# A change to a kernel

A Trainium2 kernel in raw Bass. Each change is traced through the code before it is run; then its result is given, and at the end why.

## The inputs

From the reference program:

~~~python
D_MODEL = 1024
BATCH = 1
SEQ = 1024
DEPTH = 1
DEC_BATCH = 8
DEC_SEQ = 16
PAST_LEN = 512
CHUNK = 64
HEAD_DIM = 64
A_HEADS = 8
A_KV_HEADS = 2
A_GROUP = A_HEADS // A_KV_HEADS
WINDOW = 128
WINDOW_CHUNKS = WINDOW // CHUNK
B_HEADS = 4
B_VDIM = 2 * HEAD_DIM
N_MEM = 256
X_HEADS = 4
X_HEAD_DIM = D_MODEL // X_HEADS
D_FF = 4 * D_MODEL
ROPE_THETA = 10000.0
EPS = 1e-6
Q_BLOCK = 128
A_Q = A_HEADS * HEAD_DIM
A_KV = A_KV_HEADS * HEAD_DIM
B_QK = B_HEADS * 2 * HEAD_DIM
B_V = B_HEADS * B_VDIM
D_IN = A_Q + 2 * A_KV + 2 * B_QK + B_V
D_MIX = A_Q + B_V
kernel_name = "hybrid_swa_sink_diffattn_stream_step"
_drawn_inputs = setup_inputs
def setup_inputs(seed: int = 0) -> dict:
    key = jax.random.key(seed)
    ks = jax.random.split(key, 32)
    f32 = jnp.float32
    nrm = lambda k, shape, scale: jax.random.normal(k, shape, f32) * scale
    gain = lambda k, shape: 1.0 + 0.02 * jax.random.normal(k, shape, f32)
    return {
        "x_prompt": nrm(ks[0], (BATCH, SEQ, D_MODEL), 1.0),
        "x_sample": nrm(ks[1], (DEC_BATCH, DEC_SEQ, D_MODEL), 1.0),
        "cache_swa_k": nrm(ks[2], (DEPTH, DEC_BATCH, WINDOW, A_KV_HEADS, HEAD_DIM), 1.0),
        "cache_swa_v": nrm(ks[3], (DEPTH, DEC_BATCH, WINDOW, A_KV_HEADS, HEAD_DIM), 1.0),
        "cache_diff_k": nrm(ks[4], (DEPTH, DEC_BATCH, PAST_LEN, B_HEADS, 2, HEAD_DIM), 1.0),
        "cache_diff_v": nrm(ks[5], (DEPTH, DEC_BATCH, PAST_LEN, B_HEADS, B_VDIM), 1.0),
        "cache_mem_k": nrm(ks[6], (DEPTH, DEC_BATCH, N_MEM, X_HEADS, X_HEAD_DIM), 1.0),
        "cache_mem_v": nrm(ks[7], (DEPTH, DEC_BATCH, N_MEM, X_HEADS, X_HEAD_DIM), 1.0),
        "mem_prompt": nrm(ks[8], (BATCH, N_MEM, D_MODEL), 1.0),
        "g_attn": gain(ks[9], (DEPTH, D_MODEL)),
        "w_in": nrm(ks[10], (DEPTH, D_MODEL, D_IN), D_MODEL ** -0.5),
        "a_sinks": nrm(ks[11], (DEPTH, A_HEADS), 1.0),
        "lam_q1": nrm(ks[12], (DEPTH, HEAD_DIM), 0.1),
        "lam_k1": nrm(ks[13], (DEPTH, HEAD_DIM), 0.1),
        "lam_q2": nrm(ks[14], (DEPTH, HEAD_DIM), 0.1),
        "lam_k2": nrm(ks[15], (DEPTH, HEAD_DIM), 0.1),
        "g_subln": gain(ks[16], (DEPTH, B_VDIM)),
        "w_out": nrm(ks[17], (DEPTH, D_MIX, D_MODEL), D_MIX ** -0.5),
        "g_mem": gain(ks[18], (DEPTH, D_MODEL)),
        "w_xkv": nrm(ks[19], (DEPTH, D_MODEL, 2 * D_MODEL), D_MODEL ** -0.5),
        "g_cross": gain(ks[20], (DEPTH, D_MODEL)),
        "w_xq": nrm(ks[21], (DEPTH, D_MODEL, D_MODEL), D_MODEL ** -0.5),
        "w_xo": nrm(ks[22], (DEPTH, D_MODEL, D_MODEL), D_MODEL ** -0.5),
        "g_mlp": gain(ks[23], (DEPTH, D_MODEL)),
        "w_up": nrm(ks[24], (DEPTH, D_MODEL, D_FF), D_MODEL ** -0.5),
        "w_down": nrm(ks[25], (DEPTH, D_FF, D_MODEL), D_FF ** -0.5),
        "g_final": gain(ks[26], (D_MODEL,)),
    }
def setup_inputs(seed=0):
    import zlib
    import numpy as np
    out = dict(_drawn_inputs(seed))
    spreads = {}
    factors = {'g_attn': 2.848,
     'a_sinks': 8.0,
     'lam_q2': 8.0,
     'g_subln': 5.172,
     'g_mem': 2.902,
     'g_cross': 8.0,
     'g_mlp': 3.461,
     'g_final': 2.788}
    for name, (base, spread) in spreads.items():
        noise = np.random.default_rng([zlib.crc32(name.encode()), seed]).standard_normal(out[name].shape)
        drawn = base * np.exp(spread * noise) if base else spread * noise
        out[name] = __import__('jax').numpy.asarray(drawn.astype(out[name].dtype))
    for name, factor in factors.items():
        out[name] = (out[name] * factor).astype(out[name].dtype)
    return out
~~~

## The kernel

This version passes the check below. Parts that the changes do not touch are left out, as marked.

~~~python
from contextlib import ExitStack
import concourse.bass as bass
from concourse import mybir
F32 = mybir.dt.float32
F32R = mybir.dt.float32r
ALU = mybir.AluOpType
ACT = mybir.ActivationFunctionType
AX = mybir.AxisListType
P = 128
D = 1024
KD = D // P
SEQ, DECB, DECS = 1024, 8, 16
PT = SEQ // P
TT = PT + 1
TOK = TT * P
# ... lines 16 to 19 left out
UC = 256
UE = KD * UC
DFF = 4 * D
GF = 2
NG = DFF // (GF * P)
# ... lines 25 to 44 left out
I_X = I_D2 + len(HEADS_2)
# ... lines 46 to 135 left out
def build(nc, a, o):
    ctx = ExitStack()
    with ctx:
# ... lines 139 to 155 left out
        def sem(name):
            return ctx.enter_context(nc.semaphore(name))
# ... lines 158 to 177 left out
        rstd = sb("rstd", [P, 40])
# ... lines 179 to 265 left out
        banks = ctx.enter_context(nc.psum_tensor("banks", [P, 8 * 512], F32))
        ps = [banks[:, 512 * i:512 * i + 512] for i in range(8)]
# ... lines 268 to 281 left out
        s_gain = sem("s_gain")
        s_sq = sem("s_sq")
        s_var = sem("s_var")
        s_rstd = sem("s_rstd")
# ... lines 286 to 353 left out
        s_relu = sem("s_relu")
        s_square = sem("s_square")
# ... lines 356 to 361 left out
        s_hhi = sem("s_hhi")
        s_hlo = sem("s_hlo")
        s_pv = sem("s_pv")
        s_pa = sem("s_pa")
# ... lines 366 to 372 stand in the diff
        U_IN, U_KV, U_OUT, U_XQ, U_XO, U_MLP = 0, 9, 17, 21, 25, 29
        units = ([cols(a["w_in"][0], c) for c in UNIT_ORDER] + [cols(a["w_xkv"][0], c) for c in range(8)]
                 + [cols(a[w][0], c) for w in ("w_out", "w_xq", "w_xo") for c in range(4)])
        assert len(units) == U_MLP
        Q_IN, Q_XQ = 0, Q_OUT + 4 * TT
        Q_XO = Q_XQ + 24
        Q_END = Q_XO + 4 * TT
# ... lines 380 to 385 stand in the diff
            return u % 2
        def wview(buf, u):
            return buf[:, wslot(u), :].rearrange("p (k n) -> p k n", k=KD)
# ... lines 389 to 412 left out
        def bank_of(q):
            if Q_BESIDE <= q < Q_OUT:
                return ps[beside_bank(q)][:, 0:UC]
            return ps[q % 4][:, 0:UC]
        def roped_turn(q):
            u, t = divmod(q - Q_IN, TT)
            return 8 * (u - 1) + t if u in (1, 2) and t < PT else None
        def roped_out(n):
            return ps[4 + n % 4][:, 0:2 * P].rearrange("p (h t) -> p h t", h=2)
        def roped_sets(n):
            slot = 2 if n < PT else 0
            cs = slice((n % PT) * P, (n % PT + 1) * P)
# ... lines 425 to 440 left out
        def stores(q):
# ... lines 442 to 445 left out
            if q >= Q_KV:
                c, t = divmod(q - Q_KV, MT)
                dst = mem_k if c < 4 else mem_v
                return [(dst[t * P:(t + 1) * P, (c % 4) * UC:(c % 4 + 1) * UC], slice(0, UC))]
# ... lines 450 to 467 left out
            dst = p_dst[rows] if t < PT else s_dst
# ... lines 469 to 499 left out
        def scores_before(i, j):
            first = I_X if i >= I_X else 0
            return max((H_AT[m] + k + 1 for m in range(first, i) for k in range(HALVES[STEPS[m][0]])
# ... lines 503 to 509 left out
        def prepared_on(i, j):
            on = [n for n, (m, _, b) in enumerate(PREP_LIST) if I_D2 <= m < i < I_X and b in score_banks(i, j)]
# ... lines 512 to 533 left out
        def out_bank(i):
            if i >= I_X:
                return ps[6 + i % 2]
            return ps[6][:, 0:256]
        def sample_columns(xt, pair):
            return xt[:, :, SEQ + 32 * pair:SEQ + 32 * pair + 32].rearrange("p (h b) t -> p b h t", b=2)
        def turned_back(i):
            return out_bank(i)[:, 0:256].rearrange("p (b h t) -> p b h t", b=2, h=4)
        PHASES = ((None, 0, I_X), (-2, I_X, I_END))
        U_VEC, U_ACT, U_SS, U_HID = 19, 12, 12, 7
# ... lines 544 to 549 stand in the diff
            view = buf.rearrange("p f (q r t) -> p f q r t", q=2, r=2)
            return {"a11": view[:, 0, :, 0, :], "s3": view[:, 0, :, 1, :], "a12": view[:, 1, :, 0, :],
                    "a22": view[:, 1, :, 1, :], "s1": tail[:, 0], "s2": tail[:, 1], "s4": tail[:, 2]}
        end_hi, end_lo = (x[:, 0, 0:1024].rearrange("p (f n) -> p f n", f=2) for x in (xt_hi, xt_lo))
        end_s_hi, end_s_lo = (x[:, 1, 0:768].rearrange("p (m q t) -> p m q t", m=3, q=2) for x in (xt_hi, xt_lo))
        HID = (hid_at(hid_hi, hs_hi), hid_at(hid_lo, hs_lo))
        HID_END = (hid_at(end_hi, end_s_hi), hid_at(end_lo, end_s_lo))
        DOWN = tuple({"b11": d[:, 0, :], "t2": d[:, 1, :], "b21": d[:, 2, :], "b22": d[:, 3, :],
                      "t1": e[:, 0, :], "t3": e[:, 1, :], "t4": e[:, 2, :]}
# ... lines 559 to 561 left out
        def _(sp):
# ... lines 563 to 571 left out
            def load_gain(name):
                g = a[name] if name == "g_final" else a[name][0]
                sp.dma_start(gain[:, :], g.partition_broadcast(P)).then_inc(s_gain, 16)
            def x_tile(t):
                return x_prompt[t * P:(t + 1) * P, :] if t < PT else x_sample
            def load_constants():
                sp.dma_start(pick[:, :], a["c_pick"]).then_inc(s_const, 16)
                sp.dma_start(side[:, :], a["c_side"]).then_inc(s_const, 16)
                for n, name in enumerate(("lam_q1", "lam_k1", "lam_q2", "lam_k2")):
# ... lines 581 to 623 left out
            def load_head_queries_keys(hd):
# ... lines 625 to 629 left out
                for dst, src in ((head_q, q_diff_d[0:SEQ, cs]), (head_k, dk_p[:, cs])):
                    sp.dma_start(dst, src.rearrange("(t p) n -> p t n", p=P)).then_inc(s_head_in[hd % 2], 16)
# ... lines 632 to 638 left out
            sp.wait_ge(s_av, PT)
# ... lines 640 to 728 left out
            sp.wait_ge(s_xs, norm_no(F_N3))
# ... lines 730 to 785 left out
            with sp.Fori(0, NG - 2) as i:
                sp.wait_ge(s_uplo, i * 2 + 2)
                load_up(i + 2)
                sp.wait_ge(s_downlo, i * 2 + 3)
# ... lines 790 to 799 stand in the diff
        def _(pool):
            pool.memset(mhalf[:, :], -0.5).then_inc(s_mhalf, 1)
            pool.wait_ge(s_mhalf, 1)
            def rsqrt(f):
                n = norm_no(f)
                pool.wait_ge(s_sq, n + 1)
                pool.tensor_scalar(rstd[:, n:n + 1], sumsq[:, n:n + 1], 1.0 / D, EPS, ALU.mult, ALU.add).then_inc(s_var, 1)
                pool.wait_ge(s_var, n + 1)
                pool.tensor_tensor(rstd[:, n:n + 1], rstd[:, n:n + 1], mhalf[:, 0:1], ALU.pow).then_inc(s_rstd, 1)
            def store(q):
                pool.wait_ge(s_evac, q + 1)
                src = stage if q < Q_XQ else qx_stage
                for dst, part in stores(q):
                    staged = src[:, q % 4, part]
                    if len(dst.shape) == 3 and dst.shape[0] == P:
                        staged = staged.rearrange("p (g d) -> p g d", d=HD)
                    pool.dma_start(dst, staged).then_inc(s_store[q % 4], 16)
            for t in range(TT):
                rsqrt(F_N1 + t)
# ... lines 819 to 822 left out
            for dst, src in ((sk_s, "cache_swa_k"), (sv_s, "cache_swa_v")):
                old = a[src].rearrange("l b s h d -> (l b) s (h d)")
                pool.dma_start(dst[:, 0:P - DECS, :], old[:, DECS:P, :]).then_inc(s_cache, 16)
            def rsqrt_mem():
                cs = slice(mem_no(0), mem_no(MT))
                pool.wait_ge(s_msq, MT)
                pool.tensor_scalar(rstd[:, cs], sumsq[:, cs], 1.0 / D, EPS, ALU.mult, ALU.add).then_inc(s_mvar, 1)
                pool.wait_ge(s_mvar, 1)
                pool.tensor_tensor(rstd[:, cs], rstd[:, cs], mhalf[:, 0:MT], ALU.pow).then_inc(s_mrstd, 1)
            def head_scale(i):
# ... lines 833 to 835 left out
                pool.tensor_scalar(ovar[:, k, 0:1], osum[:, k, 0:1], 1.0 / P, EPS, ALU.mult, ALU.add).then_inc(s_ovar, 1)
# ... lines 837 to 839 left out
                pool.tensor_tensor(oscale[:, k:k + 1], orstd[:, k, 0:1], rden[:, k, 0:1], ALU.mult).then_inc(s_oscale, 1)
            def store_heads(i):
                kind, x, y = STEPS[i]
                k = slot_of(i)
                if kind == "swa":
                    pool.wait_ge(s_out, i + 1)
                    dst = mix_d[x * P:(x + 1) * P, 0:512].rearrange("p (v j d) -> p v j d", v=2, j=2)[:, :, y, :]
                    pool.dma_start(dst, ostage[:, k, :].rearrange("p (v d) -> p v d", v=2)).then_inc(s_ostore[k], 16)
                    return
                pool.wait_ge(s_ofin, DIFF_NO[i] + 1)
                dst = mix_d[y * P:(y + 1) * P, 512 + x * P:512 + (x + 1) * P]
                pool.dma_start(dst, ostage[:, k, 0:dst.shape[1]]).then_inc(s_ostore[k], 16)
# ... lines 852 to 867 left out
            pool.tensor_scalar(ovar8[:, :], osum8[:, :], 1.0 / P, EPS, ALU.mult, ALU.add).then_inc(s_mix8v, 1)
# ... lines 869 to 873 left out
            for hd in range(4):
                dst = mix_d[SEQ:TOK, 512 + hd * P:512 + (hd + 1) * P].rearrange("(h b q) d -> h q b d", h=2, q=DECS)
                for n in range(2):
                    pool.dma_start(dst[n], o8_rows[n][32 * hd:32 * hd + DECS]).then_inc(s_mix8d, 16)
            for t in range(TT):
                rsqrt(F_N2 + t)
            for q in range(Q_XQ, Q_XO):
                store(q)
            for t in range(TT):
                rsqrt(F_N3 + t)
            def add_copied(g, n, t):
                pool.wait_ge(s_copied, g * U_ACT + (n + 1))
                dst = h[:, t, 0:512]
                pool.tensor_tensor(dst, dst, added[:, n % 2, :], ALU.add).then_inc(s_padd, 1)
            def add_phase(g, phase):
                t = 4 * phase
                for n, tile in enumerate((t, t + 2, t, t + 1, t + 2, t + 3)):
                    if n >= 2:
                        pool.wait_ge(s_padd, g * U_ACT + (6 * phase + n))
                    add_copied(g, 6 * phase + n, tile)
# ... lines 894 to 905 stand in the diff
        @block.scalar
        def _(act):
            def copy(out, in_, **kw):
                return nc.scalar.activation(out, in_, ACT.Copy, **kw)
            def split_hi(u):
# ... lines 911 to 913 left out
                copy(w_hi[:, wslot(u), :], w_raw[:, u % 2, :]).then_inc(s_whi, 1)
            def square(f):
                n = norm_no(f)
                if f < F_MIX:
                    act.wait_ge(s_x[f % 4], 16 * (f // 4 + 1))
                if f >= 2:
                    act.wait_ge(s_tr, 2 * min(f - 1, F_FIN))
                if f >= F_FIN + 2:
                    act.wait_ge(s_sq, n - 1)
                nc.scalar.activation(scaled[:, f % 2, :], feed_source(f), ACT.Square,
                                     accum_out=sumsq[:, n:n + 1]).then_inc(s_sq, 1)
            def turned_hi(f, tok):
                for j in range(2):
                    n = 2 * f + j
                    act.wait_ge(s_tr, n + 1)
                    copy(xt_hi[:, 4 * j:4 * j + 4, tok:tok + P],
                         ps[4 + (n + 2) % 4].rearrange("p (k t) -> p k t", k=4)).then_inc(s_xhi, 1)
# ... lines 931 to 934 left out
            def roped_hi(q):
                n = roped_turn(q)
                if n is not None:
                    act.wait_ge(s_rt, n + 1)
                    copy(roped_sets(n)[0], roped_out(n), scale=1.0 if n < PT else HD ** -0.5).then_inc(s_rthi, 1)
# ... lines 940 to 942 left out
            def first_hi(c):
                act.wait_ge(s_raw_part[c] if c < 3 else s_raw[0], 16)
                cs = slice(512 * c, 512 * c + 512)
                copy(w_hi[:, 0, cs], w_raw[:, 0, cs]).then_inc(s_whi_part if c < 3 else s_whi, 1)
            def second_hi(c):
                act.wait_ge(s_raw[1], 16)
                cs = slice(512 * c, 512 * c + 512)
                copy(w_hi[:, 1, cs], w_raw[:, 1, cs]).then_inc(s_whi_part if c < 3 else s_whi, 1)
            def split_hi_parts(u, parts):
# ... lines 952 to 954 left out
                for c in parts:
# ... lines 956 to 959 left out
                    copy(w_hi[:, wslot(u), cs], w_raw[:, u % 2, cs]).then_inc(s_whi if c == 3 else s_whp, 1)
# ... lines 961 to 991 left out
            def prep_out(n):
# ... lines 993 to 1009 left out
                elif what == "mem":
                    t, j = divmod(k, 2)
                    copy(xm_hi[:, 4 * j:4 * j + 4, t * P:(t + 1) * P], blocks).then_inc(s_memhi, 1)
                    return
                elif what == "head":
                    hd, g = divmod(k, 4)
                    dst = (q_hi if g < 2 else k_hi)[hd]
# ... lines 1017 to 1038 left out
            def turned_out(i):
                kind, x, y = STEPS[i]
                dst = turned[:, i % 2, :] if i < I_X else pt_x[:, i % 2, :]
# ... lines 1042 to 1080 left out
            def out_act(i):
# ... lines 1082 to 1090 left out
                if kind == "crosss":
                    act.wait_ge(s_oct, x + 1)
                    copy(sample_columns(xt_hi, x), turned_back(i)).then_inc(s_ohi, 1)
# ... lines 1094 to 1158 left out
            def up_half_hi(g, half):
# ... lines 1160 to 1163 left out
                copy(w_hi[:, 1, cs], w_raw[:, 1, cs]).then_inc(s_uphi, 1)
            def down_unit_hi(g):
# ... lines 1166 to 1168 left out
                else:
                    act.wait_ge(s_pv, g * U_VEC)
                copy(down_hi, down_raw).then_inc(s_downhi, 1)
                act.wait_ge(s_tdown, g * 3 + 3)
                copy(w3_hi[:, 0:2, :], t_odd)
                copy(w3_hi[:, 2, :], t_four).then_inc(s_downhi, 1)
            def relu(g, c):
                act.wait_ge(s_up, g * 3 + (c + 1))
                src = banks[:, 1024 * (c % 2):1024 * (c % 2) + 1024].rearrange("p (b n) -> p b n", b=2)
                nc.scalar.activation(sq[:, :, c * CH:(c + 1) * CH], src[:, :, 0:CH], ACT.Relu).then_inc(s_relu, 1)
            def squared(g, c):
                act.wait_ge(s_relu, g * 3 + (c + 1))
                cs = slice(c * CH, (c + 1) * CH)
                nc.scalar.activation(sq[:, :, cs], sq[:, :, cs], ACT.Square).then_inc(s_square, 1)
            def hidden_free(g, n):
                if not (isinstance(g, int) and g == 0):
                    act.wait_ge(s_hlo, g * U_HID + (n - U_HID))
            def pair_hi(g, q):
                act.wait_ge(s_mix_hid, g * U_SS + (4 * q + 2))
                cs = slice(2 * P * q, 2 * P * q + 2 * P)
                copy(hid_hi[:, :, cs], sq[:, :, cs]).then_inc(s_hhi, 1)
                act.wait_ge(s_mix_hid, g * U_SS + (4 * q + 4))
                copy(hs_hi[:, :, q, :], s_tmp[:, :, q, :]).then_inc(s_hhi, 1)
            def batch_hi(g, last):
                act.wait_ge(s_mix_hid, g * U_SS + 10)
                copy(end_hi if last else hid_hi, sq[:, :, 4 * P:8 * P]).then_inc(s_hhi, 1)
                act.wait_ge(s_mix_hid, g * U_SS + 12)
                copy(end_s_hi if last else hs_hi, s_tmp).then_inc(s_hhi, 1)
            def single_hi(g):
                if not (isinstance(g, int) and g == 0):
                    act.wait_ge(s_pv, g * U_VEC)
                copy(h8_hi, sq[:, :, SEQ:TOK]).then_inc(s_hhi, 1)
            def product_out(g, n):
                act.wait_ge(s_pa, g * U_ACT + (n + 1))
                if not (isinstance(g, int) and g == 0 and n < 2):
# ... lines 1204 to 1217 stand in the diff
                if isinstance(g, int) and g == 0:
                    act.wait_ge(s_tr, 2 * (F_N3 + TT))
                else:
                    act.wait_ge(s_pa, g * U_ACT)
# ... lines 1222 to 1224 left out
                squared(g, 1)
                pair_hi(g, 1)
            def group(g):
                up_half_hi(g + 1, 0)
                product_out(g, 0)
                product_out(g, 1)
# ... lines 1231 to 1233 left out
                squared(g, 2)
                for n in range(2, 6):
                    product_out(g, n)
                batch_hi(g, False)
                single_hi(g)
                hidden_free(g + 1, 4)
                relu(g + 1, 0)
                product_out(g, 6)
                product_out(g, 7)
                squared(g + 1, 0)
                for n in range(8, 12):
                    product_out(g, n)
# ... lines 1246 to 1248 left out
            copy(w_hi[:, 1, :], w_raw[:, 1, :]).then_inc(s_whi, 1)
            norm_beside(F_N3, Q_END)
            relu(0, 0)
            squared(0, 0)
            hidden_ahead(0)
            group(0)
            with act.Fori(0, NG - 2) as i:
                group(i + 1)
# ... lines 1257 to 1274 stand in the diff
            V = nc.vector
            rows_done = [0]
            def row(op):
# ... lines 1278 to 1284 left out
            def scale(f, gains):
                n = norm_no(f)
                dve.wait_ge(s_rstd, n + 1)
                dve.wait_ge(s_gain, 16 * gains)
                V.scalar_tensor_tensor(scaled[:, f % 2, :], feed_source(f), rstd[:, n:n + 1], gain[:, :],
                                       ALU.mult, ALU.mult).then_inc(s_xs, 1)
            def turned_lo(f, tok):
                for j in range(2):
                    n = 2 * f + j
                    dve.wait_ge(s_xhi, n + 1)
                    V.tensor_tensor(xt_lo[:, 4 * j:4 * j + 4, tok:tok + P],
                                    ps[4 + (n + 2) % 4].rearrange("p (k t) -> p k t", k=4),
# ... lines 1297 to 1313 left out
            def finish_projection(q):
                bank = bank_of(q)
# ... lines 1316 to 1322 left out
                if not n:
                    V.tensor_copy(stage[:, q % 4, :], bank[:, 0:UC]).then_inc(s_evac, 1)
                    return
                hh = n // HD
                x = bank[:, 0:n].rearrange("p (h s j) -> p h s j", h=hh, s=2)
# ... lines 1328 to 1332 left out
                V.tensor_tensor(ra.rearrange("p (h s j) -> p h s j", h=hh, s=2), x, cos, ALU.mult).then_inc(s_rope, 1)
                V.tensor_tensor(rb.rearrange("p (h s j) -> p h s j", h=hh, s=2), x[:, :, ::-1, :], sin,
                                ALU.mult).then_inc(s_rope, 1)
                if n < UC:
                    V.tensor_copy(stage[:, q % 4, n:UC], bank[:, n:UC]).then_inc(s_rope, 1)
                rope_steps[0] += 2 + (n < UC)
                dve.wait_ge(s_rope, rope_steps[0])
                V.tensor_tensor(stage[:, q % 4, 0:n], ra, rb, ALU.add).then_inc(s_evac, 1)
            def add_residual(q, first):
                c, t = divmod(q - first, TT)
                dst = h[:, t, c * UC:(c + 1) * UC]
                dve.wait_ge(s_gemm, q + 1)
                V.tensor_tensor(dst, dst, ps[q % 4][:, 0:UC], ALU.add).then_inc(s_evac, 1)
            def stage_cross_queries(q):
# ... lines 1347 to 1349 left out
                V.tensor_scalar(qx_stage[:, q % 4, :], ps[q % 4][:, 0:CH], NMEM ** -0.5, None, ALU.mult).then_inc(s_evac, 1)
# ... lines 1351 to 1382 left out
            for n in range(2):
                V.tensor_tensor_reduce(lam_p[:, n, :], lam_in[:, 2 * n, :], lam_in[:, 2 * n + 1, :], 1.0, 0.0,
                                       ALU.mult, ALU.add, lam_s[:, n:n + 1]).then_inc(s_lam, 1)
# ... lines 1386 to 1414 left out
            def scale_mem():
                dve.wait_ge(s_mrstd, 1)
                dve.wait_ge(s_gmem, 16)
                for m in range(MT):
                    n = mem_no(m)
                    V.scalar_tensor_tensor(memsc[:, m, :], memx[:, m, :], rstd[:, n:n + 1], gain_mem,
                                           ALU.mult, ALU.mult).then_inc(s_mxs, 1)
# ... lines 1422 to 1446 left out
            def combine(i):
# ... lines 1448 to 1457 left out
                if kind == "swas":
                    p = prob_parts(i, 0)
                    V.tensor_scalar(p, p, rden[:, k, 0:1], None, ALU.mult).then_inc(s_comb, 1)
                elif kind == "diff":
# ... lines 1462 to 1464 left out
                    V.scalar_tensor_tensor(p0, p1, ratio[:, k, :], p0, ALU.mult, ALU.add).then_inc(s_comb, 1)
                elif kind == "diffs":
                    dve.wait_ge(s_pt, G_AT[i - 1])
                    V.tensor_scalar(pick_c[:, i % 2, :], pick[:, :], rden[:, k, 0:1], lam_row[:, 0:1],
                                    ALU.mult, ALU.mult).then_inc(s_comb, 1)
                else:
                    p = prob_parts(i, 0)
                    V.tensor_tensor(p, p, rden[:, k, 0:n].unsqueeze(2).to_broadcast([P, n, NMEM]),
                                    ALU.mult).then_inc(s_comb, 1)
            def out_dve(i):
                kind, x, y = STEPS[i]
                bank = out_bank(i)
# ... lines 1477 to 1518 left out
            def own_stream(i):
                x = STEPS[i][1]
                o, bank = oc[:, x % 2, :], out_bank(i)
                dve.wait_ge(s_av, i + 1)
                row(V.tensor_scalar(o, bank[:, 0:256], side[:, 0:1], None, ALU.mult))
                V.scalar_tensor_tensor(o, bank[:, 256:512], side[:, 1:2], o, ALU.mult, ALU.add).then_inc(s_oc, 1)
            def head_low(n):
# ... lines 1526 to 1530 left out
                if g < 2:
                    V.scalar_tensor_tensor(q_lo[hd][:, cs], src, HD ** -0.5, q_hi[hd][:, cs].bitcast(F32),
                                           ALU.mult, ALU.subtract).then_inc(s_preplo, 1)
# ... lines 1534 to 1645 left out
            def mixed(g, n, first, count, sums):
                view = sq[:, :, first * P:(first + 2 * count) * P].rearrange("p f (q r t) -> p f q r t", q=count, r=2)
                a11, a21, a12, a22 = (view[:, f, :, r, :] for f in range(2) for r in range(2))
                s1, s2, s4 = (sums[:, m] for m in range(3))
                V.tensor_tensor(s1, a21, a22, ALU.add).then_inc(s_mix_hid, 1)
# ... lines 1651 to 1655 left out
            def pair_mixed(g, q):
                dve.wait_ge(s_square, g * 3 + (q + 1))
                mixed(g, 4 * q, 2 * q, 1, s_tmp[:, :, q:q + 1, :])
            def pair_lo(g, q):
                cs = slice(2 * P * q, 2 * P * q + 2 * P)
                dve.wait_ge(s_hhi, g * U_HID + (2 * q + 1))
                V.tensor_tensor(hid_lo[:, :, cs], sq[:, :, cs], hid_hi[:, :, cs].bitcast(F32), ALU.subtract)\
                    .then_inc(s_hlo, 1)
                dve.wait_ge(s_hhi, g * U_HID + (2 * q + 2))
                V.tensor_tensor(hs_lo[:, :, q, :], s_tmp[:, :, q, :], hs_hi[:, :, q, :].bitcast(F32), ALU.subtract)\
                    .then_inc(s_hlo, 1)
            def batch_mixed(g):
                dve.wait_ge(s_square, g * 3 + 3)
                dve.wait_ge(s_hlo, g * U_HID + 4)
# ... lines 1670 to 1699 stand in the diff
                                       ALU.mult, ALU.mult).then_inc(s_y, 1)
            def hidden_ahead(g):
                pair_mixed(g, 0)
                down_unit_lo(g)
# ... lines 1704 to 1706 left out
            def group(g):
                up_half_lo(g + 1, 0)
                add_some(g, 0, 0, 8)
# ... lines 1710 to 1713 left out
                single_lo(g)
                down_even(g + 1)
                add_some(g, 1, 0, 8)
                add_single(g)
                hidden_ahead(g + 1)
            scale(F_N3 + TT - 1, 3)
# ... lines 1720 to 1723 left out
            dve.wait_ge(s_tr, 2 * (F_N3 + TT))
            hidden_ahead(0)
            group(0)
# ... lines 1727 to 1742 stand in the diff
            mm = nc.tensor.matmul
            tr = nc.tensor.transpose
            def turn(f):
# ... lines 1746 to 1750 left out
                else:
                    pe.wait_ge(s_xs, norm_no(f) + 1)
                for j in range(2):
# ... lines 1754 to 1756 left out
                    for k in range(4):
                        blk = 4 * j + k
                        last = tr(ps[4 + (n + 2) % 4][:, k * P:(k + 1) * P], scaled[:, f % 2, blk * P:(blk + 1) * P],
                                  ident[:, :])
                    last.then_inc(s_tr, 1)
            def project(q, u, x_hi_t, x_lo_t, tok, blocks=range(KD)):
# ... lines 1763 to 1766 left out
                for k in blocks:
                    for n, (xt, w) in enumerate(((x_hi_t, hi), (x_hi_t, lo), (x_lo_t, hi))):
# ... lines 1769 to 1898 left out
            def scores(i):
# ... lines 1900 to 1904 left out
                if kind == "swas":
                    pe.wait_ge(*prepared(PREP_NO[("q_swa", PT)]))
                if kind == "swa" and y == 0:
                    pe.wait_ge(*prepared(PREP_NO[("q_swa", x)]))
                if kind == "diff" and x == 0:
                    pe.wait_ge(s_rtlo, PT + y + 1)
# ... lines 1911 to 1921 left out
                if kind == "swa":
                    first = max(x - 1, 0)
# ... lines 1924 to 1992 left out
            def turn_probs(i):
                kind, x, y = STEPS[i]
                pe.wait_ge(s_comb, i + 1)
                if i == 0:
                    pe.wait_ge(s_rtlo, 2 * PT)
# ... lines 1998 to 2090 left out
            def attention(before, first, end):
                for what, _ in PREP.get(before, ()):
                    prep(PREP_NO[what])
                for i in range(first, end + 2):
# ... lines 2095 to 2098 left out
                    if first <= i - 3 < end and STEPS[i - 3][0] == "crosss":
# ... lines 2100 to 2105 left out
                    elif len(beside) > 1:
                        project_beside(beside[0])
                    if first <= i - 2 < end:
# ... lines 2109 to 2114 left out
                    elif len(beside) == 1:
# ... lines 2116 to 2119 left out
                    if first <= i - 1 < end:
# ... lines 2121 to 2126 left out
            for c in range(4):
                pe.wait_ge(s_wlo, U_XQ + c + 1)
                for r in range(6):
# ... lines 2130 to 2134 left out
                    features(ps[q % 4][:, 0:CH], wview(w_hi, U_XQ + c)[:, :, b * P:(b + 1) * P],
# ... lines 2136 to 2142 left out
            def up(g, c, halves=None):
                for b in range(GF):
                    out = ps[2 * (c % 2) + b][:, 0:CH]
                    for k in range(KD):
# ... lines 2147 to 2149 left out
                        for n, (w, xt) in enumerate(((up_hi, xt_hi), (up_hi, xt_lo), (up_lo, xt_hi))):
                            last = mm(out, w[:, k, cols_], xt[:, k, c * CH:(c + 1) * CH],
                                      start=(k == 0 and n == 0), stop=(k == KD - 1 and n == 2))
                    if b == 0 and c == 1 and not (isinstance(g, int) and g == 0):
                        pe.wait_ge(s_hadd, g * U_VEC - 1)
                last.then_inc(s_up, 1)
            def product(bank, x, w, at, begin, hid, done):
                for n, (m, r) in enumerate(((0, 0), (0, 1), (1, 0))):
                    left = hid[m][x] if at is None else hid[m][x][:, at, :]
# ... lines 2159 to 2168 stand in the diff
                if not begun:
                    if phase == 0:
                        pe.wait_ge(s_hadd, vec)
                    pe.wait_ge(s_copied, act_ + (c - 2))
                product(4, "a11", "b11", 0, True, hid, s_pa)
                if not begun:
                    pe.wait_ge(s_copied, act_ + c)
                product(5, "a11", "b11", 1, True, hid, s_pa)
                product(6, "s1", "t1", 0, True, hid, s_pv)
                pe.wait_ge(s_copied, act_ + (c + 1))
                product(4, "s2", "t2", 0, False, hid, s_pv)
                product(7, "s1", "t1", 1, True, hid, s_pv)
                pe.wait_ge(s_copied, act_ + (c + 2))
                product(5, "s2", "t2", 1, False, hid, s_pv)
                pe.wait_ge(s_hadd, vec + (d + 1))
                product(6, "s4", "b22", 0, False, hid, s_pv)
                pe.wait_ge(s_hadd, vec + (d + 2))
                product(4, "s3", "t3", 0, False, hid, s_pv)
                pe.wait_ge(s_hadd, vec + (d + 3))
                product(7, "s4", "b22", 1, False, hid, s_pv)
                pe.wait_ge(s_hadd, vec + (d + 4))
                product(5, "s3", "t3", 1, False, hid, s_pv)
                if single:
                    pe.wait_ge(s_hlo, g * U_HID + 7)
                    pe.wait_ge(s_relu, g * 3 + 2)
                    product(3, 0, "b11", None, True, SINGLE, s_pv)
                pe.wait_ge(s_hadd, vec + (d + 5))
                product(6, "a12", "b21", 0, True, hid, s_pa)
                pe.wait_ge(s_hadd, vec + (d + 6))
                product(4, "a22", "t4", 0, False, hid, s_pa)
                pe.wait_ge(s_hadd, vec + (d + 7))
                product(7, "a12", "b21", 1, True, hid, s_pa)
                pe.wait_ge(s_hadd, vec + (d + 8))
                product(5, "a22", "t4", 1, False, hid, s_pa)
                if single:
                    pe.wait_ge(s_hadd, vec + 17)
                    product(3, 0, "t1", None, False, SINGLE, None)
                    product(3, 1, "b22", None, False, SINGLE, s_pv)
                    pe.wait_ge(s_copied, act_ + 10)
# ... lines 2208 to 2217 stand in the diff
                up(g + 1, 2)
            pe.wait_ge(s_evac, Q_END)
            pe.wait_ge(s_wlo, U_MLP + 1)
            pe.wait_ge(s_xt, 2 * (F_N3 + 6))
# ... lines 2222 to 2225 left out
            pe.wait_ge(s_xt, 2 * (F_N3 + TT))
            pe.wait_ge(s_relu, 1)
            up(0, 2)
# ... lines 2229 to 2236 stand in the diff
_OUTS = [('y_prompt', (1, SEQ, D)), ('y_sample', (DECB, DECS, D)),
         ('swa_k_prompt', (1, 1, P, 2, HD)), ('swa_v_prompt', (1, 1, P, 2, HD)),
         ('diff_k_prompt', (1, 1, SEQ, 4, 2, HD)), ('diff_v_prompt', (1, 1, SEQ, 4, 2 * HD)),
         ('mem_k_prompt', (1, 1, NMEM, 4, 256)), ('mem_v_prompt', (1, 1, NMEM, 4, 256)),
# ... lines 2241 to 2272 left out
~~~

## The check

Each version is built for the chip and then run in the instruction-level simulator with its race detector on. The run must end, and the outputs must be finite and agree with the reference within bounds. A version can fail by a data race, a semaphore race, a deadlock, NaN or inf, wrong values, a read of memory that it has not written, or a refusal by the build. The simulator fills memory that was never written with NaN and refuses most reads of bytes that still belong to an earlier tile.

## Change 1, to the kernel above

~~~diff
--- before.py
+++ after.py
@@ -366,7 +366,9 @@
         s_hadd = sem("s_hadd")
         s_copied = sem("s_copied")
         s_padd = sem("s_padd")
+        s_hlast = sem("s_hlast")
         s_y = sem("s_y")
+        s_yp = sem("s_yp")
         s_yd = [sem("s_yd0"), sem("s_yd1")]
         def cols(w, c):
             return w.rearrange("(k p) n -> p k n", p=P)[:, :, c * UC:(c + 1) * UC]
@@ -380,6 +382,8 @@
         F_N1, F_MIX, F_N2, F_N3, F_FIN = 0, 9, 18, 27, 36
         def norm_no(f):
             return f if f < F_MIX else f - TT
+        def final_no(t):
+            return norm_no(F_FIN + FINAL_ORDER.index(t))
         def mem_no(m):
             return 4 * TT + m
         def wslot(u):
@@ -544,6 +548,8 @@
         up_hi, up_lo = (w[:, 1, :].rearrange("p (k n) -> p k n", k=KD) for w in (w_hi, w_lo))
         down_raw = w_raw[:, 0, :].rearrange("p (m n) -> p m n", m=4)
         down_hi, down_lo = (w[:, 0, :].rearrange("p (m n) -> p m n", m=4) for w in (w_hi, w_lo))
+        FINAL_ORDER = (0, 8, 1, 2, 3, 4, 5, 6, 7)
+        BY_POOL = (8, 1, 2)
         square_out = w_raw[:, 1, :].rearrange("p (s n) -> p s n", s=2)
         gain_final = w_raw[:, 0, 0:D]
         def hid_at(buf, tail):
@@ -790,10 +796,13 @@
                 load_down(i + 2)
             sp.wait_ge(s_downlo, 2 * NG - 1)
             sp.dma_start(gain_final, a["g_final"].partition_broadcast(P)).then_inc(s_gain, 16)
-            for t in range(TT):
-                sp.wait_ge(s_y, t + 1)
+            for n, t in enumerate((0, 8, 3, 1, 4, 5, 2, 6, 7)):
+                if t in BY_POOL:
+                    sp.wait_ge(s_yp, BY_POOL.index(t) + 1)
+                else:
+                    sp.wait_ge(s_y, (0, 3, 4, 5, 6, 7).index(t) + 1)
                 dst = y_prompt[t * P:(t + 1) * P, :] if t < PT else y_sample
-                sp.dma_start(dst, h[:, t, :]).then_inc(s_yd[t % 2], 16)
+                sp.dma_start(dst, h[:, t, :]).then_inc(s_yd[n % 2], 16)
             sp.wait_ge(s_yd[0], 16 * 5)
             sp.wait_ge(s_yd[1], 16 * 4)
         @block.gpsimd
@@ -894,12 +903,29 @@
             with pool.Fori(0, NG - 1) as i:
                 add_phase(i, 0)
                 add_phase(i, 1)
-            add_phase(NG - 1, 0)
-            for t in range(4):
-                rsqrt(F_FIN + t)
-            add_phase(NG - 1, 1)
-            for t in range(4, TT):
-                rsqrt(F_FIN + t)
+            def final_scale(t):
+                n = final_no(t)
+                pool.wait_ge(s_rstd, n + 1)
+                pool.wait_ge(s_gain, 16 * 4)
+                pool.scalar_tensor_tensor(h[:, t, :], h[:, t, :], rstd[:, n:n + 1], gain_final,
+                                          ALU.mult, ALU.mult).then_inc(s_yp, 1)
+            end = NG - 1
+            add_phase(end, 0)
+            rsqrt(F_FIN)
+            for n, tile in ((6, 4), (7, 6)):
+                pool.wait_ge(s_padd, end * U_ACT + n)
+                add_copied(end, n, tile)
+            rsqrt(F_FIN + 1)
+            rsqrt(F_FIN + 2)
+            final_scale(8)
+            rsqrt(F_FIN + 3)
+            final_scale(1)
+            rsqrt(F_FIN + 4)
+            rsqrt(F_FIN + 5)
+            rsqrt(F_FIN + 6)
+            rsqrt(F_FIN + 7)
+            rsqrt(F_FIN + 8)
+            final_scale(2)
             pool.wait_ge(s_cache, 32)
             for i in range(4):
                 pool.wait_ge(s_store[i], store_count[i])
@@ -1204,14 +1230,16 @@
                     act.wait_ge(s_padd, g * U_ACT + (n - 1))
                 copy(added[:, n % 2, :], ps[(4, 5, 6, 4, 7, 5)[n % 6]]).then_inc(s_copied, 1)
             def final_square(t):
-                vec = (5, 6, 7, 8, 13, 14, 15, 16, 19)[t]
+                vec = (5, 6, 7, 8, 16, 17, 18, 19, 11)[t]
                 act.wait_ge(s_hadd, (NG - 1) * U_VEC + vec)
-                if t < PT:
-                    act.wait_ge(s_padd, (NG - 1) * U_ACT + (3, 4, 5, 6, 9, 10, 11, 12)[t])
-                n = norm_no(F_FIN + t)
-                if t >= 2:
+                if t < 4:
+                    act.wait_ge(s_padd, (NG - 1) * U_ACT + (3, 4, 5, 6)[t])
+                elif t < PT:
+                    act.wait_ge(s_hlast, t - 3)
+                n = final_no(t)
+                if n >= norm_no(F_FIN) + 2:
                     act.wait_ge(s_sq, n - 1)
-                nc.scalar.activation(square_out[:, t % 2, :], h[:, t, :], ACT.Square,
+                nc.scalar.activation(square_out[:, n % 2, :], h[:, t, :], ACT.Square,
                                      accum_out=sumsq[:, n:n + 1]).then_inc(s_sq, 1)
             def hidden_ahead(g):
                 down_unit_hi(g)
@@ -1257,18 +1285,17 @@
             end = NG - 1
             hidden_free(end, 7)
             relu(end, 2)
-            squared(end, 2)
             product_out(end, 0)
             product_out(end, 1)
+            squared(end, 2)
+            single_hi(end)
             batch_hi(end, True)
-            single_hi(end)
-            for n in range(2, 8):
+            for n in range(2, 6):
                 product_out(end, n)
-            for t in range(4):
-                final_square(t)
-            for n in range(8, 12):
-                product_out(end, n)
-            for t in range(4, TT):
+            final_square(0)
+            product_out(end, 6)
+            product_out(end, 7)
+            for t in FINAL_ORDER[1:]:
                 final_square(t)
         @block.vector
         def _(dve):
@@ -1670,30 +1697,41 @@
                 mixed(g, 8, 4, 2, s_tmp)
             def batch_lo(g, last):
                 hi, lo, hs, ls = (end_hi, end_lo, end_s_hi, end_s_lo) if last else (hid_hi, hid_lo, hs_hi, hs_lo)
-                dve.wait_ge(s_hhi, g * U_HID + 5)
+                dve.wait_ge(s_hhi, g * U_HID + (5 + last))
                 V.tensor_tensor(lo, sq[:, :, 4 * P:8 * P], hi.bitcast(F32), ALU.subtract).then_inc(s_hlo, 1)
-                dve.wait_ge(s_hhi, g * U_HID + 6)
+                dve.wait_ge(s_hhi, g * U_HID + (6 + last))
                 V.tensor_tensor(ls, s_tmp, hs.bitcast(F32), ALU.subtract).then_inc(s_hlo, 1)
-            def single_lo(g):
-                dve.wait_ge(s_hhi, g * U_HID + 7)
+            def single_lo(g, last=False):
+                dve.wait_ge(s_hhi, g * U_HID + (5 if last else 7))
                 V.tensor_tensor(h8_lo, sq[:, :, SEQ:TOK], h8_hi.bitcast(F32), ALU.subtract).then_inc(s_hlo, 1)
             def add_product(g, n, t, half, bank):
                 dst = h[:, t, 512 * half:512 * half + 512]
                 dve.wait_ge(s_pv, g * U_VEC + (n + 1))
                 V.tensor_tensor(dst, dst, ps[bank], ALU.add).then_inc(s_hadd, 1)
-            def add_some(g, phase, first, end):
+            def add_some(g, phase, first, end, base=8):
                 t = 4 * phase
                 for n in range(first, end):
                     if n >= 4:
-                        dve.wait_ge(s_hadd, g * U_VEC + (8 * phase + (2, 1, 4, 3)[n - 4]))
-                    add_product(g, 8 * phase + n, t + (1, 0, 3, 2, 0, 1, 2, 3)[n], 1, (6, 4, 7, 5, 6, 4, 7, 5)[n])
+                        dve.wait_ge(s_hadd, g * U_VEC + (base * phase + (2, 1, 4, 3)[n - 4]))
+                    add_product(g, base * phase + n, t + (1, 0, 3, 2, 0, 1, 2, 3)[n], 1, (6, 4, 7, 5, 6, 4, 7, 5)[n])
             def add_single(g):
                 add_product(g, 16, PT, 0, 3)
                 add_product(g, 17, PT, 1, 3)
                 dve.wait_ge(s_hadd, g * U_VEC + 17)
                 add_product(g, 18, PT, 0, 4)
+            def add_single_last(g):
+                add_product(g, 8, PT, 0, 3)
+                dve.wait_ge(s_hadd, g * U_VEC + 9)
+                add_product(g, 9, PT, 0, 2)
+                add_product(g, 10, PT, 1, 3)
+            def add_last(g):
+                for n, (t, bank) in enumerate(((4, 6), (5, 4), (6, 7), (7, 5))):
+                    dst = h[:, t, 0:512]
+                    dve.wait_ge(s_pa, g * U_ACT + (9 + n))
+                    dve.wait_ge(s_padd, g * U_ACT + 8)
+                    V.tensor_tensor(dst, dst, ps[bank], ALU.add).then_inc(s_hlast, 1)
             def final_scale(t):
-                n = norm_no(F_FIN + t)
+                n = final_no(t)
                 dve.wait_ge(s_rstd, n + 1)
                 dve.wait_ge(s_gain, 16 * 4)
                 V.scalar_tensor_tensor(h[:, t, :], h[:, t, :], rstd[:, n:n + 1], gain_final,
@@ -1727,16 +1765,16 @@
             with dve.Fori(0, NG - 2) as i:
                 group(i + 1)
             end = NG - 1
+            add_some(end, 0, 0, 4)
             batch_mixed(end)
-            add_some(end, 0, 0, 4)
+            add_some(end, 0, 4, 8)
+            single_lo(end, True)
             batch_lo(end, True)
-            single_lo(end)
-            add_some(end, 0, 4, 8)
-            add_some(end, 1, 0, 4)
+            add_single_last(end)
             final_scale(0)
-            add_some(end, 1, 4, 8)
-            add_single(end)
-            for t in range(1, TT):
+            add_some(end, 1, 0, 8, 11)
+            add_last(end)
+            for t in (3, 4, 5, 6, 7):
                 final_scale(t)
         @block.tensor
         def _(pe):
@@ -2159,10 +2197,10 @@
                     last = mm(ps[bank], left, DOWN[r][w], start=(begin and n == 0), stop=True, skip_group_check=True)
                 if done is not None:
                     last.then_inc(done, 1)
-            def pairs(g, phase, hid, single):
+            def pairs(g, phase, hid, single, d, lows):
                 vec, act_ = g * U_VEC, g * U_ACT
-                d, c = 8 * phase, 6 * phase
-                pe.wait_ge(s_hlo, g * U_HID + (4 + 2 * phase))
+                c = 6 * phase
+                pe.wait_ge(s_hlo, g * U_HID + lows)
                 if phase == 0:
                     pe.wait_ge(s_downlo, g * 2 + 2)
                 begun = isinstance(g, int) and g == 0 and phase == 0
@@ -2208,10 +2246,10 @@
                     product(4, 1, "b21", None, True, SINGLE, s_pv)
             SINGLE = tuple({f: x[:, f, :] for f in range(GF)} for x in (h8_hi, h8_lo))
             def group(g):
-                pairs(g, 0, HID, False)
+                pairs(g, 0, HID, False, 0, 4)
                 pe.wait_ge(s_relu, g * 3 + 3)
                 up(g + 1, 0, -1)
-                pairs(g, 1, HID, True)
+                pairs(g, 1, HID, True, 8, 6)
                 pe.wait_ge(s_relu, g * 3 + 2)
                 up(g + 1, 1)
                 pe.wait_ge(s_relu, g * 3 + 4)
@@ -2229,8 +2267,16 @@
             group(0)
             with pe.Fori(0, NG - 2) as i:
                 group(i + 1)
-            pairs(NG - 1, 0, HID, False)
-            pairs(NG - 1, 1, HID_END, True)
+            end = NG - 1
+            pairs(end, 0, HID, False, 0, 4)
+            pe.wait_ge(s_hlo, end * U_HID + 5)
+            pe.wait_ge(s_relu, end * 3 + 2)
+            product(3, 0, "b11", None, True, SINGLE, s_pv)
+            product(2, 1, "b21", None, True, SINGLE, s_pv)
+            pe.wait_ge(s_hadd, end * U_VEC + 9)
+            product(3, 0, "t1", None, False, SINGLE, None)
+            product(3, 1, "b22", None, False, SINGLE, s_pv)
+            pairs(end, 1, HID_END, False, 11, 7)
 _INS = ['x_prompt', 'x_sample', 'cache_swa_k', 'cache_swa_v', 'cache_diff_k', 'cache_diff_v', 'cache_mem_k',
         'cache_mem_v', 'mem_prompt', 'g_attn', 'w_in', 'a_sinks', 'lam_q1', 'lam_k1', 'lam_q2', 'lam_k2', 'g_subln',
         'w_out', 'g_mem', 'w_xkv', 'g_cross', 'w_xq', 'w_xo', 'g_mlp', 'w_up', 'w_down', 'g_final']
~~~

### Trace

1. The hunks, in diff order.
 - Semaphores: adds `s_hlast` and `s_yp`.
 - `final_no`, `FINAL_ORDER`, `BY_POOL`: a new order for the final norm, indexing `rstd` and `sumsq`.
 - sp: the store order becomes 0,8,3,1,4,5,2,6,7, waiting on `s_yp` or `s_y`, with `s_yd[n % 2]`.
 - gpsimd: `final_scale` on `h` for tiles 8, 1, 2; only two adds (n=6, 7) remain in the last phase.
 - scalar `final_square`: new `vec` table, `s_hlast`, `square_out[:, n % 2]`.
 - scalar tail: the order is now `relu`, products 0 and 1, `squared`, `single_hi`, `batch_hi`, then the rest.
 - vector: `batch_lo` and `single_lo` counts, `add_some` base, `add_single_last` (banks 3, 2), `add_last`, and a new tail.
 - tensor: `pairs` takes `d` and `lows`; the single tile's products move between the phases, using banks 3 and 2.

2. `s_pv` in the last group. Phase 0 of `pairs` with `single` False gives 8 increments (6,4,7,5,6,4,7,5). The single products give 9 (bank 3, b11), 10 (bank 2, b21) and 11 (bank 3, b22); t1 gives none. Phase 1 gives 12..19. On vector, `add_product(g, 8..10)` waits for 9, 10, 11, and `add_some(end, 1, 0, 8, 11)` waits for 12..19. Both sides total U_VEC = 19.

3. `s_hadd`. Phase 0 reaches 8, single 11, phase 1 19. PE waits `vec + (d + 1)` .. `(d + 8)` with d=11, so 12..19, matching the adds on the same banks. Inside `add_some`, n=4 waits for 11+2=13, the add of tile 4 from bank 4. `final_square` for tile 4 waits for 16 (n=4), tile 5 for 17, 6 for 18, 7 for 19, and tile 8 for 11. Each is that tile's last add of the second half, or all three adds of tile 8. These close.

4. Bank 2 and bank 3 for the single tile. Could `up` output still be unread there? `up(end, 1)` wrote banks 2 and 3, and `relu(end, 1)` reads them. PE executes `pe.wait_ge(s_relu, end * 3 + 2)` first. Bank 3 is extended with t1 after `s_hadd` 9, the vector read of bank 3. The b11 product begins its bank with start, so t1 and b22 accumulate onto it; bank 2 is a different bank, so b21's start clears nothing of bank 3. Closed.

5. `add_last`. PE issues `s_pa` 7, 8 for a11 products, then 9 (bank 6), 10 (bank 4), 11 (bank 7), 12 (bank 5). `add_last` waits for `9 + n` with banks 6,4,7,5 and tiles 4,5,6,7. Pool has added tiles 4 and 6 by `s_padd` 8, which `add_last` awaits. `final_square` waits for `s_hlast` 1..4. Counts agree.

6. Deadlock in the tails? ACT products 0 and 1 need `s_pa` 1 and 2, and PE issues those after `s_hlo` +4. Vector makes adds 1..4 first, so PE reaches the `s_hadd` +5 wait. Vector's `batch_mixed` needs `s_square` +3, which ACT supplies after products 0 and 1. Adds 5..8 follow, and PE finishes phase 0. `single_lo` needs `s_hhi` +5 from `single_hi`; `batch_lo` needs 6 and 7 from `batch_hi`. `s_hlo` 5 frees PE's single products, and 7 frees phase 1. ACT's `final_square(0)` needs `s_hadd` +5 and `s_padd` +3, both from phase 0. Pool's `rsqrt(F_FIN)` follows that, then the adds for n=6 and 7. No cycle appears.

7. Now the ACT reorder itself. Who orders the bytes that `single_hi(end)` reads? It is `copy(h8_hi, sq[:, :, SEQ:TOK])`, columns 1024 to 1151. They are written in place by `squared(end, 2)`: `cs = slice(c * CH, (c + 1) * CH)`. The CH line is left out, but three chunks cover TOK = 9*128 = 1152, so CH = 384 and c=2 covers 768..1151. The read range lies wholly inside what the preceding instruction writes.

8. What wait stands between them? `single_hi` with g = end executes only `act.wait_ge(s_pv, g * U_VEC)`, meaning the earlier groups' vector-side products are done. That is a PE count complete before this group's phase 0 `s_pv` products, and product 0 of this group has already been issued behind it. It says nothing of the Square. The Square's own signal is `s_square`, awaited only by vector in `pair_mixed` and `batch_mixed`.

9. How did the old order close this? Formerly `batch_hi(end, True)` stood between them. It waits for `s_mix_hid` +10 and +12, and vector increments those only after `dve.wait_ge(s_square, g * 3 + 3)`. So completion of the Square reached ACT through vector. The loop body `group` keeps `batch_hi` before `single_hi`, so only the new tail loses the path.

10. Does ACT's queue order suffice? The Trainium skill's page "VectorE: DVE Perf Modes" reports stale same-engine read-after-write without a semaphore, and names a ScalarE accumulator output used by the next op too. Strict FIFO issue is not completion. The kernel follows the same rule: `squared` waits for `s_relu` before reading what `relu` wrote on the same engine, and `rsqrt` waits for `s_var`. Here the two instructions are adjacent, so no intervening wait helps; the write and the read of `sq[:, :, 1024:1152]` are unordered on every schedule.

11. Remaining places. Vector's `single_lo(end, True)` reads `sq` after `s_hhi` +5 and after its own `batch_mixed` wait for `s_square`, so it is ordered. Pool's `scalar_tensor_tensor` has SBUF operands only (`h`, `rstd`, `gain_final`), so no PSUM rule is broken. It waits for `s_rstd`, which follows `s_sq` for that tile, so ACT's read of `h` is over. Stores number 5 on even n and 4 on odd n, matching the last two `s_yd` waits. The `s_y` index list (0,3,4,5,6,7) matches vector's order, and `s_yp` matches 8, 1, 2. `square_out` slots alternate by n, with `s_sq` awaited at n-1.

12. Weighing: counters, banks and progress all close. The exception is the ACT read-after-write from `squared(end, 2)` to `single_hi(end)`, present in every run. Values might even come out right in a simulator that executes in order, yet the race detector should see an unordered write and read of SBUF. Forecast: a data race on `sq`.

Verdict before the run: it fails with a data race (chance of passing: 8 in 100).

### Result

The version was refused by the build.

~~~text
ValueError: I-1158: Engine Pool is invalid for TensorScalarPtr instruction. Must be DVE. A scalar_tensor_tensor runs only on the Vector engine (DVE), and the compiler refuses the program. Use nc.vector.scalar_tensor_tensor
  line 2316, in kernel: build(nc, a, o)
  line 808, in build: @block.gpsimd
  line 920, in _: final_scale(8)
  line 910, in final_scale: pool.scalar_tensor_tensor(h[:, t, :], h[:, t, :], rstd[:, n:n + 1], gain_final,
~~~

## Trying a fix

The message says that Pool is invalid for a `scalar_tensor_tensor`, which only the Vector engine runs; the build stops at line 910, inside `final_scale(8)` called from line 920. Change 1 added that function under `@block.gpsimd` for tiles 8, 1 and 2, and step 11 checked its memory spaces, not whether Pool accepts the instruction. A repair can keep Pool scaling these tiles: two `tensor_tensor` multiplies, a form Pool already builds, with `rstd` broadcast over D columns. The second reads `h[:, t, :]` that the first writes, so a semaphore must stand between them. It is the only printed Pool use of the operation. The refusal also hid the unordered read found in steps 7 to 10: `single_hi(end)` directly follows `squared(end, 2)`. A wait for `s_square` at `end * 3 + 3` supplies that order and keeps the new sequence.

~~~diff
--- before.py
+++ after.py
@@ -370,4 +370,5 @@
         s_y = sem("s_y")
         s_yp = sem("s_yp")
+        s_ynorm = sem("s_ynorm")
         s_yd = [sem("s_yd0"), sem("s_yd1")]
         def cols(w, c):
@@ -908,6 +909,8 @@
                 pool.wait_ge(s_rstd, n + 1)
                 pool.wait_ge(s_gain, 16 * 4)
-                pool.scalar_tensor_tensor(h[:, t, :], h[:, t, :], rstd[:, n:n + 1], gain_final,
-                                          ALU.mult, ALU.mult).then_inc(s_yp, 1)
+                pool.tensor_tensor(h[:, t, :], h[:, t, :], rstd[:, n:n + 1].to_broadcast([P, D]),
+                                   ALU.mult).then_inc(s_ynorm, 1)
+                pool.wait_ge(s_ynorm, BY_POOL.index(t) + 1)
+                pool.tensor_tensor(h[:, t, :], h[:, t, :], gain_final, ALU.mult).then_inc(s_yp, 1)
             end = NG - 1
             add_phase(end, 0)
@@ -1289,4 +1292,5 @@
             product_out(end, 1)
             squared(end, 2)
+            act.wait_ge(s_square, end * 3 + 3)
             single_hi(end)
             batch_hi(end, True)
~~~

In `final_scale` Pool now computes only with `tensor_tensor`, and `s_ynorm` counts 1, 2, 3 in the order 8, 1, 2, so the second multiply follows the first. `s_yp` still rises once per tile, leaving the stores unchanged. The Square's third increment lets ACT pass its new wait without help from another engine, so no cycle arises. Remaining risks are the two-dimensional `to_broadcast`, one more semaphore, and a race elsewhere in the reordered tails that the refusal hid; the printed counts close. Chance of passing: 82 in 100.

The patched version passed the check.

The run confirms that Pool's two `tensor_tensor` multiplies build and that the patched version passes the check; it was not run on a chip. The patch cures the fault and keeps Pool on tiles 8, 1 and 2. It gives up the fused operation, for two passes over each row with a wait between, and any overlap of `squared(end, 2)` with `single_hi(end)`. The added `s_square` wait was not tested alone, so that race is not proven.

## Why change 1 failed

The deciding rule comes from the build's message: a `scalar_tensor_tensor` belongs to the Vector engine, wherever its operands lie. Before the change all nine tiles met that rule, because the final norm was scaled only in the vector block, by `V.scalar_tensor_tensor`. The builder checks an instruction's engine as it executes `build`, so the refusal came before any count, wait or access could be tried.

On a chip. The build refuses this version, so no program exists and nothing reaches a chip.

The trace in hindsight. Step 11 went wrong. It cleared the new Pool instruction because it "has SBUF operands only (`h`, `rstd`, `gain_final`), so no PSUM rule is broken". Legal memory was taken for a legal engine; whether Pool accepts the instruction at all was never asked. The printed code gave a warning: before the change every printed `scalar_tensor_tensor` is issued as `V.`, while the printed Pool lines, waits and loops apart, use only `memset`, `tensor_scalar`, `tensor_tensor` and DMAs. That pattern is a hint, not the rule.

Steps 7 to 10 describe a different fault, and their reading of the waits holds. No run showed it: the build stopped first, and the patched version already has the wait on `s_square` before `single_hi(end)`. Step 12 went wrong in calling this race the one exception and in forecasting it as the result: a build refusal is met before any simulated access.

To carry over. When a change moves an operation such as `scalar_tensor_tensor` to another engine, check that this engine accepts that instruction form, apart from where its operands lie, before weighing any race: a refusal at build time comes first.
